# A change to a kernel

A Trainium2 kernel in raw Bass for eight cores. Each change is traced through the code before it is run; then its result is given, and at the end why.

## The inputs

From the reference program:

~~~python
D_MODEL = 1024
BATCH = 8
SEQ = 2048
DEPTH = 1
D_CONV = 1024
CONV_W = 3
N_HEADS = 16
HEAD_DIM = 64
N_KV = 4
GROUP = N_HEADS // N_KV
D_ATT = N_HEADS * HEAD_DIM
D_KV = N_KV * HEAD_DIM
CMP_LEN = 32
CMP_STRIDE = 16
CMP_HID = 128
SLC_LEN = 64
N_SEL = 8
WINDOW = 512
Q_BLOCK = 64
N_MIXERS = 2
NORM_EPS = 1e-6
SPLITS = (D_CONV, D_CONV, D_CONV, D_CONV,
          D_ATT,
          D_KV, D_KV, D_KV, D_KV, D_KV, D_KV,
          3 * N_HEADS,
          D_ATT,
          N_MIXERS * D_MODEL)
N_IN = 4 * D_CONV + 2 * D_ATT + 6 * D_KV + 3 * N_HEADS + N_MIXERS * D_MODEL
def setup_inputs(seed: int = 0) -> dict:
    key = jax.random.key(seed)
    ks = jax.random.split(key, 16)
    nrm = lambda k, shape, scale: jax.random.normal(k, shape, jnp.float32) * scale
    return {
        "x": nrm(ks[0], (BATCH, SEQ, D_MODEL), 1.0),
        "norm_w": 1.0 + nrm(ks[1], (DEPTH, D_MODEL), 0.02),
        "w_in": nrm(ks[2], (DEPTH, D_MODEL, N_IN), D_MODEL ** -0.5),
        "conv_w": nrm(ks[3], (DEPTH, CONV_W, D_CONV), CONV_W ** -0.5),
        "conv_b": nrm(ks[4], (DEPTH, D_CONV), 0.02),
        "cmp_pe_k": nrm(ks[5], (DEPTH, CMP_LEN, HEAD_DIM), 0.1),
        "cmp_pe_v": nrm(ks[6], (DEPTH, CMP_LEN, HEAD_DIM), 0.1),
        "cmp_w1_k": nrm(ks[7], (DEPTH, CMP_LEN * HEAD_DIM, CMP_HID), (CMP_LEN * HEAD_DIM) ** -0.5),
        "cmp_w2_k": nrm(ks[8], (DEPTH, CMP_HID, HEAD_DIM), CMP_HID ** -0.5),
        "cmp_w1_v": nrm(ks[9], (DEPTH, CMP_LEN * HEAD_DIM, CMP_HID), (CMP_LEN * HEAD_DIM) ** -0.5),
        "cmp_w2_v": nrm(ks[10], (DEPTH, CMP_HID, HEAD_DIM), CMP_HID ** -0.5),
        "w_proj_a": nrm(ks[11], (DEPTH, D_CONV, D_MODEL), D_CONV ** -0.5),
        "w_proj_b": nrm(ks[12], (DEPTH, D_ATT, D_MODEL), D_ATT ** -0.5),
        "w_out": nrm(ks[13], (DEPTH, D_MODEL, D_MODEL), D_MODEL ** -0.5),
        "final_norm_w": 1.0 + nrm(ks[14], (D_MODEL,), 0.02),
    }
~~~

## The kernel

This version passes the check below. Parts that the changes do not touch are left out, as marked.

~~~python
from collections import namedtuple
import ml_dtypes
import numpy as np
import concourse.bass as bass
import concourse.mybir as mybir
from concourse.bass_utils import run_bass_kernel_spmd
F32 = mybir.dt.float32
BF16 = mybir.dt.bfloat16
AF = mybir.ActivationFunctionType
ALU = mybir.AluOpType
D = 1024
T = 2048
NH = 16
NG = 4
HD = 64
N_IN = 9776
NEG = -30000.0
EPS = 1e-6
O_HA, O_B, O_C, O_ZA, O_Q = 0, 1024, 2048, 3072, 4096
O_KC, O_VC, O_KS, O_VS, O_KW, O_VW = 5120, 5376, 5632, 5888, 6144, 6400
O_GN, O_ZB, O_GM = 6656, 6704, 7728
NCMP = 127
def _bf16r(x):
    u = np.ascontiguousarray(x, dtype=np.float32).view(np.uint32).astype(np.uint64)
    r = ((u + 0x7FFF + ((u >> 16) & 1)) >> 16) << 16
    return (r & 0xFFFFFFFF).astype(np.uint32).view(np.float32)
def _consts():
    c = {}
    c["ident"] = np.eye(128, dtype=np.float32)
    k = np.arange(128)[:, None]
    t = np.arange(128)[None, :]
    c["tri"] = np.stack([np.where(k <= t, 0.0, NEG), np.where(k > t, 0.0, NEG)], 1).astype(np.float32)
    tt = np.arange(T)
    key = np.arange(T)
    alk = np.stack([np.ones(T), np.ones(T), 64.0 * (key // 64), 64.0 * (key // 64), key % 64, key % 64, 64.0 * (key // 64), key % 64]).astype(np.float32)
    E = NEG * (key[None, :] // 64 == np.arange(32)[:, None]).astype(np.float32)
# ... lines 37 to 43 left out
    c["kaug_c"] = np.tile(kc[:, :, None, :], (1, 1, NG, 1)).reshape(64, 4, NG * NCMP).astype(np.float32)
# ... lines 45 to 53 left out
        slo = _bf16r(np.float32(slopes[h] - shi).reshape(1))[0]
        slo2 = _bf16r(np.float32(np.float64(slopes[h]) - np.float64(shi) - np.float64(slo)).reshape(1))[0]
        qal[0, h], qal[1, h] = ahi, alo
        qal[2, h], qal[3, h], qal[4, h], qal[5, h] = shi, slo, shi, slo
        qal[6, h], qal[7, h] = slo2, slo2
    c["qal"] = qal
    cs = 16 * np.arange(NCMP)
    ce = cs + 31
    ss = 64 * np.arange(32)
    ov = ((cs[:, None] <= ss[None, :] + 63) & (ce[:, None] >= ss[None, :])).astype(np.float32)
    vcc = np.concatenate([np.ones((NCMP, 1), np.float32), ov], 1)
    c["vcc"] = np.tile(vcc[:, None, :], (1, NG, 1))
    cur = (tt // 64)[:, None]
    j = np.arange(32)[None, :]
    forced = (j == 0) | (j == cur) | (j == cur - 1)
    F = np.where(forced, 100.0, np.where(j <= cur, 0.0, -100.0)).astype(np.float32)
    c["fimp"] = np.ascontiguousarray(F.reshape(16, 128, 32).transpose(1, 0, 2))
    return {n: np.ascontiguousarray(a).astype(ml_dtypes.bfloat16) for n, a in c.items()}
_CONST_SHAPES = {"ident": [128, 128], "tri": [128, 2, 128], "kaug_s": [64, T], "kaug_w": [32, T],
                 "kaug_c": [64, 4, NG * NCMP], "stair": [32, T], "qal": [8, NH, T], "vcc": [NCMP, NG, 33],
                 "fimp": [128, 16, 32]}
_IN_SHAPES = {"x": [T, D], "w_in": [D, N_IN], "nw_b": [128, D], "conv_wT": [128, 8, 3], "conv_bT": [128, 8],
              "peT_k": [64, 64], "peT_v": [64, 64], "w1k": [2048, 128], "w1v": [2048, 128],
              "w2k": [128, 64], "w2v": [128, 64], "wpa": [D, D], "wpb": [D, D], "wo": [D, D], "fnw_b": [128, D]}
Step = namedtuple("Step", "n kind G g tg hl kt r i_lo i_hi first last unit c w")
Job = namedtuple("Job", "k seg kind a b i n slot")
CONV_UNITS = [0, 2, 2, 3, 0, 2, 2, 3, 0, 2, 2, 3, 1, 3, 3, 4]
O_CONV = {"h": O_HA, "c": O_C, "a": O_ZA, "b": O_B}
CONV_KINDS = "hcab"
def _plan_steps():
    segs, n, unit, c, w = {}, 0, 0, 0, 0
    def add(seg, kind, G, hl, kts):
        nonlocal n, unit, c, w
        tg = G % 4
        for kt in kts:
            r = kt - 4 * tg
            i_hi = min(3, r + 4) if kind == "w" else 3
            segs.setdefault(seg, []).append(
                Step(n, kind, G, G // 4, tg, hl, kt, r, 0 if kind == "c" else max(0, r), i_hi,
                     kt == kts[0], kt == kts[-1], unit, c, w))
            n += 1
        unit += 1
        if kind == "c":
            c += 1
        else:
            w += 1
    for hl in range(4):
        add(-1, "c", 0, hl, [0])
    for G in range(16):
        tg = G % 4
        for hl in range(4):
            add(G, "w", G, hl, list(range(max(0, 4 * tg - 4), 4 * tg + 4)))
        for hl in range(4):
            add(G, "s", G, hl, list(range(4 * tg + 4)))
            if G < 15:
                for nxt in ((0, 1), (2,), (3,), ())[hl]:
                    add(G, "c", G + 1, nxt, [0])
    return segs
def _parts(kind):
    return {"n": 1, "o": 2}.get(kind, 8)
def _plan_jobs(segs):
    by_seg = {-1: []}
    for tg in range(4):
        front = [("kc", p, tg) for p in range(4)]
        if tg < 3:
            front += [("Q", tg, 0), ("Q", tg, 1)]
        by_seg[-1] += front + [("K", 0, tg), ("V", 0, tg)]
    unit = 0
    for G in range(16):
        g, tg = G // 4, G % 4
        conv = []
        for _ in range(CONV_UNITS[G]):
            conv += [(kind, unit // 4, unit % 4) for kind in CONV_KINDS]
            unit += 1
        jobs = [("Q", G + 3, 0), ("Q", G + 3, 1)] if G + 3 < 16 else []
        jobs += conv
        if g + 1 < NG:
            jobs += [("K", g + 1, tg), ("V", g + 1, tg)]
        mid = len(jobs) // 2 if G < 15 else len(jobs)
        jobs[mid:mid] = [("z", G, 0), ("z", G, 1)]
        if G:
            jobs.insert((len(jobs) * 3) // 5, ("o", G - 1, 0))
        jobs.insert(2 if tg == 0 else 3, ("n", G, 0))
        by_seg[G] = jobs
    assert unit == 32
    out, count, quota = [], {}, []
    for seg in sorted(by_seg):
        steps = segs.get(seg, [])
        total = sum(_parts(kind) for kind, _, _ in by_seg[seg])
        given = [(total * (i + 1)) // len(steps) for i in range(len(steps))]
        if seg >= 0:
            quota += [g1 - g0 for g0, g1 in zip([0] + given, given)]
        else:
            quota += [0] * len(steps)
        done = 0
        for pos, (kind, a, b) in enumerate(by_seg[seg]):
            done += _parts(kind)
            at = -1 if seg < 0 else steps[[x >= done for x in given].index(True)].n
            n_front = len(by_seg[-1])
            k = len(out)
            slot = 2 + k % 4 if seg < 0 else 6 + (k - n_front) % 2
            out.append(Job(k, seg, kind, a, b, count.get(kind, 0), at, slot))
            count[kind] = count.get(kind, 0) + 1
    return out, quota
SEGS = _plan_steps()
STEPS = [s for seg in sorted(SEGS) for s in SEGS[seg]]
N_STEPS = len(STEPS)
JOBS, QUOTA = _plan_jobs(SEGS)
FRONT = [j for j in JOBS if j.seg < 0]
DENSE = [j for j in JOBS if j.seg >= 0]
JOB = {(j.kind, j.a, j.b): j for j in JOBS}
SEG_END = {seg: SEGS[seg][-1].n + 1 for seg in SEGS}
def build_nc():
    nc = bass.Bass("TRN2", target_bir_lowering=False)
    dr = {}
    for n, s in list(_IN_SHAPES.items()) + list(_CONST_SHAPES.items()):
        dr[n] = nc.dram_tensor(n, s, BF16 if n in _CONST_SHAPES else F32, kind="ExternalInput").ap()
    out_d = nc.dram_tensor("out", [T, D], F32, kind="ExternalOutput").ap()
    a_d = nc.dram_tensor("scr_a", [8, 128, T], BF16, kind="Internal").ap().rearrange("k p t -> p k t")
    b_d = nc.dram_tensor("scr_b", [8, 128, T], BF16, kind="Internal").ap().rearrange("k p t -> p k t")
# ... lines 174 to 177 left out
    PS = [nc.alloc_psum_tensor("psb%d" % i, [128, 512], F32) for i in range(8)]
    psbf = lambda i: PS[i][:, :].bitcast(BF16)
    total = 212000 // 32 * 32
    arena = nc.alloc_sbuf_tensor("s_arena", [128, total // 4], F32)
    base = nc.sbuf_base - total
    place = {"at": 0, "end": total}
    def ar(n, shp, dt):
        size = -(-int(np.prod(shp[1:])) * (4 if dt == F32 else 2) // 32) * 32
        t = nc.alloc_sbuf_tensor_at("s_" + n, shp, dt, offset=base + place["at"])
        place["at"] += size
        assert place["at"] <= place["end"], (n, place["at"], place["end"])
        return t
    hT = ar("hT", [128, 8, T], BF16)
    ident = ar("ident", [128, 128], BF16)
# ... lines 192 to 198 left out
    Q = ar("Q", [128, 4, T], BF16)
    at_V = place["at"]
    V2s = [ar("V2%d" % i, [128, 16, 2, 65], BF16) for i in range(2)]
# ... lines 202 to 207 left out
    tri = ar("tri", [128, 2, 128], BF16)
    gates = ar("gates", [128, 16, 48], F32)
    KC = ar("KC", [128, 4, NG * NCMP], BF16)
    VC = ar("VC", [NCMP, NG, 97], BF16)
# ... lines 212 to 253 left out
    xns = [nc.alloc_sbuf_tensor_at("s_xn%d" % i, [128, D], BF16, offset=base + at_u + 2048 * i) for i in range(4)]
    def wslot(n, off, shp):
        return nc.alloc_sbuf_tensor_at("s_" + n, shp, BF16, offset=base + off)
    at_wa = at_V + 2 * 4160
# ... lines 258 to 293 left out
    s_job = sem("dense_mm")
# ... lines 295 to 298 left out
    s_S, s_exp, s_pv, s_O = [sem(n) for n in ("scores", "exp", "pv", "O_unit")]
# ... lines 300 to 309 left out
    def wa_loads(i):
        return sum(4 if wa_blocks[m][0] == "KV" else 1 for m in range(i % 4, i + 1, 4))
    def wa_last_job(i):
        name = wa_blocks[i]
        if name == "KC":
            return JOB["kc", 1, 3]
        if name == "VC":
            return JOB["kc", 3, 3]
        kind, g = name
        return {"Q": JOB["Q", 4 * g + 3, 1], "KV": JOB["V", g, 3]}.get(kind) or JOB["z", 4 * g + 3, 1]
    def tcols(tg):
        return slice(tg * 512, (tg + 1) * 512)
    def read_out(j):
        return {"kc": (s_kce, j.i + 1), "Q": (s_q, 2 * j.i + 2), "K": (s_k, 2 * j.i + 2),
                "V": (s_v, j.i + 1), "z": (s_zs, j.i + 1), "n": (s_nq, 4 * j.i + 4), "o": (s_oT, j.i + 1),
                "h": (s_has, j.i + 1), "c": (s_u, j.i + 1), "a": (s_sz, j.i + 1), "b": (s_yb, j.i + 1)}[j.kind]
    def pe_transpose_x(tt):
        tensor.wait_ge(s_xn, tt + 1)
        if tt >= 2:
            tensor.wait_ge(s_hT, tt - 1)
        pv = psbf(tt % 2)
        for k in range(8):
            mm = tensor.transpose(pv[:, k * 128:(k + 1) * 128], xns[tt % 4][:, k * 128:(k + 1) * 128], ident[:, :])
        mm.then_inc(s_xT, 1)
    def pe_dense(jobs, ring):
        for pos, j in enumerate(jobs):
            bank = PS[j.slot]
            if pos >= ring:
                tensor.wait_ge(*read_out(jobs[pos - ring]))
                if jobs[pos - ring].kind == "kc":
                    tensor.wait_ge(s_kco, jobs[pos - ring].i + 1)
            elif j.seg == 0 and pos < 2:
                tensor.wait_ge(s_gat, 2)
            if j.kind in ("kc", "Q", "K"):
                if j.kind == "kc":
                    (slot, _), c0, tg = wa_at[("KC", "VC")[j.a // 2]], 128 * (j.a % 2), j.b
                    tensor.wait_ge(l_wa[slot], 16)
                elif j.kind == "Q":
                    (slot, _), c0, tg = wa_at["Q", j.a // 4], 128 * j.b, j.a % 4
                    tensor.wait_ge(l_wa[slot], 16 * wa_loads(wa_blocks.index(("Q", j.a // 4))))
                else:
                    (slot, _), c0, tg = wa_at["KV", j.a], 0, j.b
                    tensor.wait_ge(l_wa[slot], 16 * wa_loads(wa_blocks.index(("KV", j.a))))
                for k in range(8):
                    mm = tensor.matmul(bank[:, :], wa[slot][:, k, c0:c0 + 128], hT[:, k, tcols(tg)], start=(k == 0), stop=(k == 7))
                    if k == 7:
                        mm.then_inc(s_job, 1)
                    yield
            elif j.kind == "V":
                slot = wa_at["KV", j.a][0]
                for i in range(4):
                    t0 = j.b * 512 + i * 128
                    for k in range(8):
                        mm = tensor.matmul(bank[:, 128 * i:128 * (i + 1)], hT[:, k, t0:t0 + 128], wa[slot][:, k, 128:256],
                                           start=(k == 0), stop=(k == 7))
                        if i == 3 and k == 7:
                            mm.then_inc(s_job, 1)
                        if k % 4 == 3:
                            yield
            elif j.kind == "z":
                slot = wa_at["Z", j.a // 4][0]
                tensor.wait_ge(l_wa[slot], 16 * wa_loads(wa_blocks.index(("Z", j.a // 4))))
                for i in range(2):
                    t0 = (j.a % 4) * 512 + j.b * 256 + i * 128
                    for k in range(8):
                        mm = tensor.matmul(bank[:, 256 * i:256 * (i + 1)], hT[:, k, t0:t0 + 128], wa[slot][:, k, :],
                                           start=(k == 0), stop=(k == 7))
                        if i == 1 and k == 7:
                            mm.then_inc(s_job, 1)
                        if k % 2 == 1:
                            yield
            elif j.kind == "n":
                tensor.wait_ge(s_sel, j.a + 1)
                for i in range(4):
                    mm = tensor.transpose(psbf(j.slot)[0:32, i * 128:(i + 1) * 128], negws[j.a % 2][:, i, :], ident[:, :])
                mm.then_inc(s_job, 1)
                yield
            elif j.kind == "o":
                for i in range(4):
                    tensor.wait_ge(s_ob, 4 * j.a + i + 1)
                    for c in range(2):
                        mm = tensor.transpose(psbf(j.slot)[:, c * 512 + i * 128:c * 512 + (i + 1) * 128],
                                              obts[i][:, c * 128:(c + 1) * 128], ident[:, :])
                    if i == 3:
                        mm.then_inc(s_job, 1)
                    if i % 2 == 1:
                        yield
            else:
                s = 4 * (j.a % 2) + CONV_KINDS.index(j.kind)
                tensor.wait_ge(l_wc[s], 16 * (j.a // 2 + 1))
                for k in range(8):
                    mm = tensor.matmul(bank[:, :], wc[s][:, k, :], hT[:, k, tcols(j.b)], start=(k == 0), stop=(k == 7))
                    if k == 7:
                        mm.then_inc(s_job, 1)
                    yield
    def pe_front():
        tensor.wait_ge(l_id, 16)
        for tt in range(4):
            pe_transpose_x(tt)
        dense = pe_dense(FRONT, 4)
        for tg in range(4):
            n_jobs = len([j for j in FRONT if j.b == tg and j.kind != "Q" or j.a == tg and j.kind == "Q"])
            tensor.wait_ge(s_hT, 4 * tg + 4)
            for q in range(4):
                for _ in range(8 * (n_jobs * (q + 1) // 4 - n_jobs * q // 4)):
                    next(dense)
                if tg < 3:
                    pe_transpose_x(4 * tg + 4 + q)
            if tg == 0:
                tensor.wait_ge(l_gn, 16)
# ... lines 420 to 424 left out
    def pe_compress():
# ... lines 426 to 430 left out
        tensor.wait_ge(s_v, 4)
        for which, (w1, pe_) in enumerate(((w1k, pek), (w1v, pev))):
            for p in range(32):
                mm = tensor.matmul(PS[4 + which][:, 0:2], w1[:, p, :], pe_[:, 2 * p:2 * p + 2], start=(p == 0), stop=(p == 31))
            mm.then_inc(s_pb, 1)
        def second(e):
            tensor.wait_ge(s_hid, e + 1)
            if e >= 2:
                tensor.wait_ge(s_kcv, e - 1)
            if e % 2 == 0:
                tensor.matmul(PS[2][0:64, 0:NCMP], w2k[:, :], hids[0][:, 0:NCMP], start=True, stop=True).then_inc(s_c2, 1)
            else:
                tensor.matmul(PS[3][0:NCMP, 0:64], hids[1][:, 0:NCMP], w2v[:, :], start=True, stop=True).then_inc(s_c2, 1)
        for e in range(8):
            src, w1 = ((kcTs, w1k), (vcTs, w1v))[e % 2]
            for p in range(32):
                mm = tensor.matmul(PS[e % 2][:, 0:NCMP], w1[:, p, :], src[e // 2][:, p:p + 16 * (NCMP - 1) + 1:16],
                                   start=(p == 0), stop=(p == 31))
            mm.then_inc(s_cm, 1)
            if e:
                second(e - 1)
        second(7)
    def pe_scores(s):
        bank, q0 = PS[s.n % 3], s.tg * 512
        if s.kind == "c":
            m = 32 * s.tg + 31
            mm = tensor.matmul(bank[0:m, :], KC[:, s.tg, s.g * NCMP:s.g * NCMP + m], Q[:, s.hl, q0:q0 + 512], start=True, stop=True)
        else:
            if s.kind == "s" and s.first:
                tensor.wait_ge(s_nq, 4 * s.G + s.hl + 1)
            c0, c1 = s.i_lo * 128, (s.i_hi + 1) * 128
            up = s.r >= 0
            lo = s.kind == "w" and 0 <= s.r + 4 <= 3
            K, rows = (KSs[s.g % 2], 128) if s.kind == "s" else (KWs[s.g % 2], 96)
            mm = tensor.matmul(bank[:, c0:c1], K[0:rows, s.kt * 128:(s.kt + 1) * 128], Q[0:rows, s.hl, q0 + c0:q0 + c1],
                               start=True, stop=not (up or lo))
            if up:
                mm = tensor.matmul(bank[:, s.r * 128:(s.r + 1) * 128], ident[:, :], tri[:, 0, :], start=False, stop=True)
            if lo:
                mm = tensor.matmul(bank[:, (s.r + 4) * 128:(s.r + 5) * 128], ident[:, :], tri[:, 1, :], start=False, stop=True)
        mm.then_inc(s_S, 1)
    def pe_pv(s):
        tensor.wait_ge(s_exp, s.n + 1)
        P, acc = Pbs[s.n % 4], PS[3 + s.unit % 3]
        if s.first and s.unit >= 3:
            old = [o for o in STEPS if o.unit == s.unit - 3 and o.last][0]
            if old.kind == "c":
                tensor.wait_ge(s_ci, old.c + 1)
            else:
                tensor.wait_ge(s_O, old.w + 1)
        if s.kind == "c":
            m = 32 * s.tg + 31
            for i in range(4):
                mm = tensor.matmul(acc[:, i * 97:(i + 1) * 97], P[0:m, i * 128:(i + 1) * 128], VC[0:m, s.g, :], start=True, stop=True)
        else:
            vb = 0 if s.kind == "s" else 1
            for i in range(s.i_lo, s.i_hi + 1):
                mm = tensor.matmul(acc[:, i * 65:(i + 1) * 65], P[:, i * 128:(i + 1) * 128], V2s[s.g % 2][:, s.kt, vb, :],
                                   start=(s.first and i == s.i_lo), stop=(s.kt == 4 * s.tg + i), skip_group_check=True)
        mm.then_inc(s_pv, 1)
    def pe_attention():
        tensor.wait_ge(s_kcv, 8)
        tensor.wait_ge(l_kcvc, 16 * 2)
        tensor.wait_ge(l_cst, 16 * 4)
        tensor.wait_ge(l_aug, 16 * 4)
        tensor.wait_ge(s_zero, 4)
        tensor.wait_ge(s_pbe, 2)
        tensor.wait_ge(s_q, 12)
        tensor.wait_ge(l_q[0], 16 * 2)
        dense = pe_dense(DENSE, 2)
        for s in STEPS:
            if s.G < 15 and s.kind == "w" and s.first and s.hl == 0:
                tensor.wait_ge(l_q[(s.G + 1) % 4], 16 * 2 * ((s.G + 1) // 4 + 1))
                tensor.wait_ge(s_q, 4 * (s.G + 2))
            if s.kind == "w" and s.first and s.hl == 0 and s.tg == 0:
                tensor.wait_ge(s_k, 8 * (s.g + 1))
                tensor.wait_ge(s_v, 4 * (s.g + 1))
            pe_scores(s)
            for _ in range(QUOTA[s.n]):
                next(dense)
            if s.n >= 2:
                pe_pv(STEPS[s.n - 2])
        pe_pv(STEPS[-2])
        pe_pv(STEPS[-1])
    def pe_out(tt, banks):
        tensor.wait_ge(s_mix, 8 * (tt // 4 + 1))
        if tt == 0:
            tensor.wait_ge(l_wo, 16 * 2)
        if 1 <= tt <= 12:
            tensor.wait_ge(s_xadd, 2 * tt)
        for hf in range(2):
            for k in range(8):
                mm = tensor.matmul(PS[banks[hf]][:, :], mixs[(tt // 4) % 2][:, k, (tt % 4) * 128:(tt % 4 + 1) * 128], wos[hf][:, k, :],
                                   start=(k == 0), stop=(k == 7))
        mm.then_inc(s_po, 1)
    def pe_tail():
        tensor.wait_ge(s_exp, N_STEPS)
        tensor.wait_ge(s_O, 128)
        for j in DENSE[-2:]:
            tensor.wait_ge(*read_out(j))
        it = 0
        for tg in range(4):
            for c in range(8):
                for q, (blk, evac) in enumerate(((0, s_sg0), (2, s_m), (1, s_sg1), (3, s_mb))):
                    m = 4 * it + q
                    if m >= 6:
                        tensor.wait_ge((s_sg0, s_m, s_sg1, s_mb)[(m - 6) % 4], (m - 6) // 4 + 1)
                    if tg == 0 and c % 2 == 0:
                        tensor.wait_ge(l_wt[4 * (c // 2) + blk], 16)
                    if c == 0 and q == 1:
                        tensor.wait_ge(l_a[tg % 2], 16 * (tg // 2 + 1))
                    if c == 0 and q == 3:
                        tensor.wait_ge(l_b[tg % 2], 16 * (tg // 2 + 1))
                    for k in range(8):
# ... lines 545 to 548 left out
                it += 1
                if tg == 0 and c == 3:
                    tensor.wait_ge(s_oT, 15)
                    for i in range(4):
                        tensor.wait_ge(s_ob, 60 + i + 1)
                        for cc in range(2):
                            mm = tensor.transpose(psbf(6)[:, cc * 512 + i * 128:cc * 512 + (i + 1) * 128],
                                                  obts[i][:, cc * 128:(cc + 1) * 128], ident[:, :])
                    mm.then_inc(s_job, 1)
                    tensor.wait_ge(s_oT, 16)
                if tg and c % 2 == 1:
                    pe_out(4 * (tg - 1) + c // 2, (6, 7))
        tensor.wait_ge(s_mix, 32)
        for i, banks in enumerate(((6, 7), (0, 1), (2, 3), (4, 5))):
            pe_out(12 + i, banks)
    def act_square(tt):
        scalar.wait_ge(l_x[tt % 4], 16 * (tt // 4 + 1))
        scalar.activation(junk[:, :], xts[tt % 4][:, :], AF.Square, scale=1.0 / 32, accum_out=stat[:, tt:tt + 1]).then_inc(s_ms, 1)
        scalar.wait_ge(s_ms, tt + 1)
        scalar.activation(stat[:, 16 + tt:17 + tt], stat[:, tt:tt + 1], AF.Sqrt, bias=EPS).then_inc(s_rt, 1)
    def act_hT(tt):
        if tt + 3 < 16:
            act_square(tt + 3)
        scalar.wait_ge(s_xT, tt + 1)
        scalar.copy(hT[:, :, tt * 128:(tt + 1) * 128], psbf(tt % 2).rearrange("p (k t) -> p k t", k=8)).then_inc(s_hT, 1)
    def act_job(j):
        if j.kind in ("K", "V", "n", "o", "c", "b"):
            return
        scalar.wait_ge(s_job, j.k + 1)
        if j.kind == "kc":
            dst = (kcTs, vcTs)[j.a // 2][2 * (j.a % 2) + 1]
            scalar.copy(dst[:, tcols(j.b)], PS[j.slot][64:128, :]).then_inc(s_kco, 1)
        elif j.kind == "Q":
            for h in range(2):
                scalar.activation(Q[0:64, 2 * j.b + h, tcols(j.a % 4)], PS[j.slot][64 * h:64 * h + 64, :], AF.Copy, scale=0.125).then_inc(s_q, 1)
        elif j.kind == "z":
            if j.i >= 2:
                scalar.wait_ge(s_zs, j.i - 1)
            scalar.activation(zth[j.i % 2][:, :], PS[j.slot][:, :], AF.Tanh, scale=0.5).then_inc(s_zt, 1)
        elif j.kind == "h":
            if j.i >= 2:
                scalar.wait_ge(s_u, j.i - 1)
            scalar.copy(has[j.i % 2][:, :], PS[j.slot][:, :]).then_inc(s_has, 1)
        elif j.kind == "a":
            if j.i >= 2:
                scalar.wait_ge(s_oa, j.i - 1)
            scalar.activation(sz[j.i % 2][:, :], PS[j.slot][:, :], AF.Tanh, scale=0.5).then_inc(s_st, 1)
    def front_jobs(tg):
        return [j for j in FRONT if (j.a if j.kind == "Q" else j.b) == tg]
    def act_front():
        for tt in range(3):
# ... lines 600 to 602 left out
        for tg in range(4):
            jobs = front_jobs(tg)
            for q in range(4):
                for j in jobs[len(jobs) * q // 4:len(jobs) * (q + 1) // 4]:
                    act_job(j)
                if tg < 3:
                    act_hT(4 * tg + 4 + q)
        for hf in range(2):
            scalar.wait_ge(s_gn, 8 * hf + 8)
            scalar.activation(gates[:, 8 * hf:8 * hf + 8, :], PS[6 + hf][:, 0:384].rearrange("p (t c) -> p t c", t=8),
                              AF.Sigmoid).then_inc(s_gat, 1)
    def act_compress():
        for which in range(2):
            scalar.wait_ge(s_pb, which + 1)
            scalar.copy(stat[:, 48 + which:49 + which], PS[4 + which][:, 0:1]).then_inc(s_pbe, 1)
        scalar.wait_ge(s_pbe, 2)
        for e in range(8):
            scalar.wait_ge(s_cm, e + 1)
            if e >= 2:
                scalar.wait_ge(s_c2, e - 1)
            scalar.activation(hids[e % 2][:, 0:NCMP], PS[e % 2][:, 0:NCMP], AF.Silu, bias=stat[:, 48 + e % 2:49 + e % 2]).then_inc(s_hid, 1)
    def act_attention():
        pos = 0
        for s in STEPS:
            scalar.wait_ge(s_S, s.n + 1)
            P, bank = Pbs[s.n % 4], PS[s.n % 3]
            if s.kind == "c":
                m = 32 * s.tg + 31
                scalar.activation(P[0:m, :], bank[0:m, :], AF.Exp).then_inc(s_exp, 1)
            else:
                c0, c1 = s.i_lo * 128, (s.i_hi + 1) * 128
                scalar.activation(P[:, c0:c1], bank[:, c0:c1], AF.Exp).then_inc(s_exp, 1)
            while pos < len(DENSE) and DENSE[pos].n < s.n:
                act_job(DENSE[pos])
                pos += 1
        for j in DENSE[pos:]:
            act_job(j)
    def act_tail():
        scalar.wait_ge(s_oa, 32)
        scalar.wait_ge(s_zs, 32)
        def mean_square(tt):
            scalar.wait_ge(s_xadd, 2 * tt + 2)
            scalar.activation(junk2[:, :], xr[tt % 3][:, :], AF.Square, scale=1.0 / 32, accum_out=stat[:, 50 + tt:51 + tt]).then_inc(s_fs, 1)
            scalar.wait_ge(s_fs, tt + 1)
            scalar.activation(stat[:, 70 + tt:71 + tt], stat[:, 50 + tt:51 + tt], AF.Sqrt, bias=EPS).then_inc(s_fq, 1)
        it = 0
        for tg in range(4):
            for c in range(8):
                p = it % 2
                scalar.wait_ge(s_pt, 4 * it + 1)
                if it >= 2:
                    scalar.wait_ge(s_mix, it - 1)
                scalar.activation(sgs[p][0][:, :], PS[(4 * it) % 6][:, :], AF.Sigmoid).then_inc(s_sg0, 1)
                scalar.wait_ge(s_pt, 4 * it + 3)
                scalar.activation(sgs[p][1][:, :], PS[(4 * it + 2) % 6][:, :], AF.Sigmoid).then_inc(s_sg1, 1)
                it += 1
                if tg and c % 2 == 0 and (tg > 1 or c):
                    mean_square(4 * (tg - 1) + c // 2 - 1)
        for tt in range(11, 16):
            mean_square(tt)
    def dve_xn(tt):
        vector.wait_ge(s_rt, tt + 1)
        vector.reciprocal(stat[:, 32 + tt:33 + tt], stat[:, 16 + tt:17 + tt]).then_inc(s_rs, 1)
        vector.wait_ge(s_rs, tt + 1)
        if tt >= 4:
            vector.wait_ge(s_xT, tt - 3)
        vector.scalar_tensor_tensor(out=xns[tt % 4][:, :], in0=xts[tt % 4][:, :], scalar=stat[:, 32 + tt:33 + tt],
                                    in1=nwb[:, :], op0=ALU.mult, op1=ALU.mult).then_inc(s_xn, 1)
    def dve_job(j):
        if j.kind == "Q":
            return
        if j.kind == "z":
            vector.wait_ge(s_zt, j.i + 1)
            if j.a >= 2:
                vector.wait_ge(s_ob, 4 * (j.a - 1))
            vector.scalar_tensor_tensor(out=zsil[j.a % 2][:, 2 * j.b:2 * j.b + 2, :], in0=zth[j.i % 2].rearrange("p (i c) -> p i c", i=2),
                                        scalar=1.0, in1=PS[j.slot][:, :].rearrange("p (i c) -> p i c", i=2),
                                        op0=ALU.add, op1=ALU.mult).then_inc(s_zs, 1)
            return
        if j.kind == "h":
            return
        if j.kind == "a":
            vector.wait_ge(s_st, j.i + 1)
            vector.scalar_tensor_tensor(out=sz[j.i % 2][:, :], in0=sz[j.i % 2][:, :], scalar=1.0, in1=PS[j.slot][:, :],
                                        op0=ALU.add, op1=ALU.mult).then_inc(s_sz, 1)
            return
        vector.wait_ge(s_job, j.k + 1)
        if j.kind == "kc":
            dst = (kcTs, vcTs)[j.a // 2][2 * (j.a % 2)]
            vector.tensor_copy(dst[:, tcols(j.b)], PS[j.slot][0:64, :]).then_inc(s_kce, 1)
        elif j.kind == "K":
            vector.tensor_copy(KSs[j.a % 2][0:64, tcols(j.b)], PS[j.slot][0:64, :]).then_inc(s_k, 1)
            vector.tensor_copy(KWs[j.a % 2][0:64, tcols(j.b)], PS[j.slot][64:128, :]).then_inc(s_k, 1)
        elif j.kind == "V":
            vector.tensor_copy(V2s[j.a % 2][:, 4 * j.b:4 * j.b + 4, :, 0:64],
                               PS[j.slot][:, :].rearrange("p (i b d) -> p i b d", i=4, b=2)).then_inc(s_v, 1)
        elif j.kind == "n":
            for hl in range(4):
                vector.tensor_copy(Q[96:128, hl, tcols(j.a % 4)], psbf(j.slot)[0:32, 0:512]).then_inc(s_nq, 1)
        elif j.kind == "o":
            dve_obt(j.a, j.slot)
        elif j.kind == "c":
            o, ct, p = 2 + j.b * 512, j.a, j.i % 2
            vector.wait_ge(s_has, j.i + 1)
            vector.tensor_tensor(u[:, o:o + 512], PS[j.slot][:, :], has[p][:, :], op=ALU.mult).then_inc(s_u, 1)
            vector.wait_ge(s_u, j.i + 1)
            if j.i >= 2:
                vector.wait_ge(s_oa, j.i - 1)
            vector.tensor_scalar(y[p][:, :], u[:, o:o + 512], cwT[:, ct, 2:3], cbT[:, ct:ct + 1], op0=ALU.mult, op1=ALU.add).then_inc(s_y0, 1)
            vector.wait_ge(s_y0, j.i + 1)
            vector.scalar_tensor_tensor(out=y[p][:, :], in0=u[:, o - 1:o + 511], scalar=cwT[:, ct, 1:2], in1=y[p][:, :],
                                        op0=ALU.mult, op1=ALU.add).then_inc(s_y1, 1)
            vector.wait_ge(s_y1, j.i + 1)
            vector.scalar_tensor_tensor(out=y[p][:, :], in0=u[:, o - 2:o + 510], scalar=cwT[:, ct, 0:1], in1=y[p][:, :],
                                        op0=ALU.mult, op1=ALU.add).then_inc(s_y2, 1)
        elif j.kind == "b":
            p = j.i % 2
            vector.wait_ge(s_y2, j.i + 1)
            vector.tensor_tensor(y[p][:, :], PS[j.slot][:, :], y[p][:, :], op=ALU.mult).then_inc(s_yb, 1)
            vector.wait_ge(s_yb, j.i + 1)
            vector.wait_ge(s_sz, j.i + 1)
            if j.i >= 3:
                vector.wait_ge(t_a[j.i % 3], 16 * (j.i // 3))
            vector.tensor_tensor(oas[j.i % 3][:, :], y[p][:, :], sz[p][:, :], op=ALU.mult).then_inc(s_oa, 1)
    def dve_obt(G, slot):
        if G >= 2:
            vector.wait_ge(t_b[G % 2], 16 * (G // 2))
        vector.tensor_copy(obs[G % 2][:, :, :], psbf(slot).rearrange("p (j t) -> p j t", j=2)).then_inc(s_oT, 1)
# ... lines 731 to 736 left out
        for tg in range(4):
# ... lines 738 to 749 left out
    def dve_compress():
        vector.wait_ge(l_kcvc, 16 * 2)
        for g in range(NG):
            vector.wait_ge(s_c2, 2 * g + 1)
            vector.tensor_copy(KC[0:64, :, g * NCMP:(g + 1) * NCMP],
                               PS[2][0:64, 0:NCMP].unsqueeze(1).to_broadcast([64, 4, NCMP])).then_inc(s_kcv, 1)
            vector.wait_ge(s_c2, 2 * g + 2)
            vector.tensor_copy(VC[:, g, 0:64], PS[3][0:NCMP, 0:64]).then_inc(s_kcv, 1)
    def dve_cmp(s):
        c, acc = s.c, PS[3 + s.unit % 3][:, 0:388].rearrange("p (i c) -> p i c", i=4)
        vector.wait_ge(s_pv, s.n + 1)
        if s.G >= 2:
            vector.wait_ge(s_pr, 4 * (s.G - 1))
        vector.tensor_copy(O_sts[s.G % 2][:, 0, :, s.hl, :], acc[:, :, 0:65]).then_inc(s_oc, 1)
        vector.tensor_scalar(rsc[:, 0:4], acc[:, :, 64], 1e-30, None, op0=ALU.max).then_inc(s_r1, 1)
        vector.wait_ge(s_r1, c + 1)
        vector.reciprocal(rsc[:, 4:8], rsc[:, 0:4]).then_inc(s_r2, 1)
        vector.wait_ge(s_r2, c + 1)
        share = rsc[:, 4:8].unsqueeze(2).to_broadcast([128, 4, 32])
        dst = impacc if s.hl == 0 else impt
        vector.tensor_tensor(dst[:, :, :], acc[:, :, 65:97], share, op=ALU.mult).then_inc(s_ci, 1)
        if s.hl:
            vector.wait_ge(s_ci, c + 1)
            if s.hl > 1:
                vector.wait_ge(s_im, 3 * s.G + s.hl - 1)
            vector.tensor_tensor(impacc[:, :, :], impacc[:, :, :], impt[:, :, :], op=ALU.add).then_inc(s_im, 1)
        if s.hl == 3:
            vector.wait_ge(s_im, 3 * s.G + 3)
            vector.tensor_tensor(impm[:, :, :], impacc[:, :, :], fimp[:, 4 * s.tg:4 * s.tg + 4, :], op=ALU.add).then_inc(s_impm, 1)
            vector.wait_ge(s_impm, s.G + 1)
            for i in range(4):
                vector.max(top8[:, i, :], impm[:, i, :]).then_inc(s_top, 1)
            vector.wait_ge(s_top, 4 * s.G + 4)
            vector.tensor_tensor(negws[s.G % 2][:, :, :], impm[:, :, :], top8[:, :, 7:8].to_broadcast([128, 4, 32]),
                                 op=ALU.is_lt).then_inc(s_sel, 1)
    def dve_unit(s):
        vector.wait_ge(s_pv, s.n + 1)
        if s.G >= 2:
            vector.wait_ge(s_pr, 4 * (s.G - 1))
        O_st = O_sts[s.G % 2]
        vector.tensor_copy(O_st[:, 1 if s.kind == "s" else 2, :, s.hl, :],
                           PS[3 + s.unit % 3][:, 0:260].rearrange("p (i c) -> p i c", i=4)).then_inc(s_O, 1)
        if s.kind == "s" and s.hl == 3:
            vector.wait_ge(s_O, s.w + 1)
            vector.wait_ge(s_oc, 4 * s.G + 4)
            vector.tensor_scalar(coef[:, :, :, :], O_st[:, :, :, :, 64], 1e-30, None, op0=ALU.max).then_inc(s_cf1, 1)
            vector.wait_ge(s_cf1, s.G + 1)
            if s.G:
                vector.wait_ge(s_pr, 4 * s.G)
            vector.reciprocal(coef2[:, :, :, :], coef[:, :, :, :]).then_inc(s_cf2, 1)
            vector.wait_ge(s_cf2, s.G + 1)
            vector.tensor_tensor(coef2[:, :, :, :], coef2[:, :, :, :],
                                 gates[:, 4 * s.tg:4 * s.tg + 4, 12 * s.g:12 * s.g + 12].rearrange("p i (h b) -> p b i h", b=3),
                                 op=ALU.mult).then_inc(s_cf3, 1)
    def dve_attention():
        vector.memset(u[:, 0:2], 0.0).then_inc(s_cw, 1)
        vector.wait_ge(s_cw, 4)
        pos = 0
        for n in range(2, N_STEPS + 2):
            while pos < len(DENSE) and DENSE[pos].n <= n - 2:
                dve_job(DENSE[pos])
                pos += 1
            s = STEPS[n - 2]
            if s.kind == "c":
                dve_cmp(s)
            elif s.last:
                dve_unit(s)
        for j in DENSE[pos:]:
            dve_job(j)
    def dve_residual(tt):
        banks = (6, 7) if tt < 13 else (2 * (tt - 13), 2 * (tt - 13) + 1)
        vector.wait_ge(s_po, tt + 1)
        vector.wait_ge(l_xr[tt % 3], 16 * (tt // 3 + 1))
        for hf in range(2):
            cols = slice(hf * 512, (hf + 1) * 512)
            vector.tensor_tensor(xr[tt % 3][:, cols], PS[banks[hf]][:, :], xr[tt % 3][:, cols], op=ALU.add).then_inc(s_xadd, 1)
    def dve_final(tt):
        vector.wait_ge(s_fq, tt + 1)
        vector.reciprocal(stat[:, 90 + tt:91 + tt], stat[:, 70 + tt:71 + tt]).then_inc(s_fr, 1)
        vector.wait_ge(s_fr, tt + 1)
        vector.wait_ge(s_xadd, 2 * tt + 2)
        if tt >= 2:
            vector.wait_ge(t_out[tt % 2], 16 * (tt // 2))
        vector.scalar_tensor_tensor(out=os_[tt % 2][:, :], in0=xr[tt % 3][:, :], scalar=stat[:, 90 + tt:91 + tt], in1=fnw[:, :],
                                    op0=ALU.mult, op1=ALU.mult).then_inc(s_fo, 1)
    def dve_tail():
        vector.wait_ge(l_fnw, 16)
        it = 0
        for tg in range(4):
            for c in range(8):
# ... lines 840 to 849 left out
                vector.wait_ge(s_mb, it + 1)
                if it >= 16 and c == 0:
                    vector.wait_ge(s_po, 4 * (tg - 1))
                vector.tensor_tensor(mixs[tg % 2][:, c, :], ms[p][:, :], sgs[p][1][:, :], op=ALU.add).then_inc(s_mix, 1)
                it += 1
                if tg == 0 and c == 3:
                    vector.wait_ge(s_job, len(JOBS) + 1)
                    dve_obt(15, 6)
                if tg and c % 2 == 0 and (tg > 1 or c):
                    dve_final(4 * (tg - 1) + c // 2 - 2) if 4 * (tg - 1) + c // 2 >= 2 else None
                    dve_residual(4 * (tg - 1) + c // 2 - 1)
        for tt in range(11, 16):
# ... lines 862 to 864 left out
    def load_wa(i):
        name = wa_blocks[i]
        if i >= 4:
            gpsimd.wait_ge(s_job, wa_last_job(i - 4).k + 1)
        if name in ("KC", "VC"):
            off = O_KC if name == "KC" else O_VC
            gpsimd.dma_start(out=wa[i % 4][:, :, :], in_=wv["w_in"][:, :, off:off + 256]).then_inc(l_wa[i % 4], 16)
        elif name[0] == "KV":
            for q, off in enumerate((O_KS, O_KW, O_VS, O_VW)):
                off += 64 * name[1]
                gpsimd.dma_start(out=wa[i % 4][:, :, 64 * q:64 * q + 64], in_=wv["w_in"][:, :, off:off + 64]).then_inc(l_wa[i % 4], 16)
        else:
            off = (O_Q if name[0] == "Q" else O_ZB) + 256 * name[1]
            gpsimd.dma_start(out=wa[i % 4][:, :, :], in_=wv["w_in"][:, :, off:off + 256]).then_inc(l_wa[i % 4], 16)
    def load_conv(ct):
        for i, kind in enumerate(CONV_KINDS):
            s = 4 * (ct % 2) + i
            if ct >= 2:
                gpsimd.wait_ge(s_job, JOB[kind, ct - 2, 3].k + 1)
            off = O_CONV[kind] + 128 * ct
            gpsimd.dma_start(out=wc[s][:, :, :], in_=wv["w_in"][:, :, off:off + 128]).then_inc(l_wc[s], 16)
    def load_tail(i):
        cp, kind = i // 4, i % 4
        src, off = (("w_in", O_GM), ("w_in", O_GM + D), ("wpa", 0), ("wpb", 0))[kind]
        gpsimd.dma_start(out=wt[i][:, :, :], in_=wv[src][:, :, off + 256 * cp:off + 256 * cp + 256]).then_inc(l_wt[i], 16)
    def pool_front():
        load_wa(0)
# ... lines 892 to 908 left out
    def pool_combine(G):
        O_st, tg = O_sts[G % 2], G % 4
        gpsimd.wait_ge(s_cf3, G + 1)
        for i in range(4):
# ... lines 913 to 920 left out
            gpsimd.tensor_tensor(o4[:, :], prod[:, 0, :, :].rearrange("p h d -> p (h d)"),
                                 prod[:, 1, :, :].rearrange("p h d -> p (h d)"), op=ALU.add).then_inc(s_o1, 1)
            gpsimd.wait_ge(s_o1, n + 1)
            gpsimd.tensor_tensor(o4[:, :], o4[:, :], prod[:, 2, :, :].rearrange("p h d -> p (h d)"), op=ALU.add).then_inc(s_o2, 1)
            gpsimd.wait_ge(s_o2, n + 1)
            gpsimd.wait_ge(s_zs, 2 * G + i // 2 + 1)
            if G:
                gpsimd.wait_ge(s_job, JOB["o", G - 1, 0].k + 1)
            gpsimd.tensor_tensor(obts[i][:, :], o4[:, :], zsil[G % 2][:, i, :], op=ALU.mult).then_inc(s_ob, 1)
    def pool_attention():
        for G in range(16):
# ... lines 932 to 948 left out
            if G == 13:
                gpsimd.wait_ge(s_job, JOB["Q", 15, 1].k + 1)
                load_tail(5)
        gpsimd.wait_ge(s_job, JOB["z", 15, 1].k + 1)
        gpsimd.wait_ge(s_y2, 32)
        for i in range(6, 13):
# ... lines 955 to 963 left out
    def sp_qaug(G):
        s = G % 4
        if G >= 4:
            sync.wait_ge(s_S, SEG_END[G - 4])
        sync.dma_start(out=Q[96:128, :, tcols(s)], in_=dr["stair"][:, tcols(s)].unsqueeze(1).to_broadcast([32, 4, 512])).then_inc(l_q[s], 16)
        sync.dma_start(out=Q[64:72, :, tcols(s)], in_=dr["qal"][:, 4 * (G // 4):4 * (G // 4) + 4, tcols(s)]).then_inc(l_q[s], 16)
    def sp_front():
        def load_x(tt):
            if tt >= 4:
                sync.wait_ge(s_xn, tt - 3)
            sync.dma_start(out=xts[tt % 4][:, :], in_=xv[tt]).then_inc(l_x[tt % 4], 16)
        sync.dma_start(out=ident[:, :], in_=dr["ident"]).then_inc(l_id, 16)
        load_x(0)
        sync.dma_start(out=nwb[:, :], in_=dr["nw_b"]).then_inc(l_nw, 16)
        for tt in range(1, 5):
            load_x(tt)
        sync.dma_start(out=tri[:, :, :], in_=dr["tri"]).then_inc(l_cst, 16)
        sync.dma_start(out=fimp[:, :, :], in_=dr["fimp"]).then_inc(l_cst, 16)
        sync.dma_start(out=cwT[:, :, :], in_=dr["conv_wT"]).then_inc(l_cst, 16)
# ... lines 983 to 991 left out
        for G in range(3):
            sp_qaug(G)
    def sp_attention():
        for G in range(16):
            if G + 3 < 16:
                sp_qaug(G + 3)
            for j in DENSE:
                if j.seg == G and j.kind == "b":
                    sync.wait_ge(s_oa, j.i + 1)
                    sync.dma_start(out=a_d[:, j.a, tcols(j.b)], in_=oas[j.i % 3][:, :]).then_inc(t_a[j.i % 3], 16)
                elif j.seg == G and j.kind == "o":
                    sp_store_b(j.a)
    def sp_store_b(G):
        sync.wait_ge(s_oT, G + 1)
        sync.dma_start(out=b_d[:, 2 * (G // 4):2 * (G // 4) + 2, tcols(G % 4)], in_=obs[G % 2][:, :, :]).then_inc(t_b[G % 2], 16)
    def sp_load_b(tg):
        sync.wait_ge(t_b[tg % 2], 16 * (6 + tg // 2 + 1))
        if tg >= 2:
            sync.wait_ge(s_pt, 32 * (tg - 1))
        sync.dma_start(out=tbs[tg % 2][:, :, :], in_=b_d[:, :, tcols(tg)]).then_inc(l_b[tg % 2], 16)
    def sp_load_a(tg):
        for i in range(3):
            sync.wait_ge(t_a[i], 16 * len(range(i, 32, 3)))
        if tg >= 2:
            sync.wait_ge(s_pt, 32 * (tg - 1))
        sync.dma_start(out=tas[tg % 2][:, :, :], in_=a_d[:, :, tcols(tg)]).then_inc(l_a[tg % 2], 16)
    def sp_tail():
        def load_x(tt):
            if tt >= 3:
                sync.wait_ge(s_fo, tt - 2)
            sync.dma_start(out=xr[tt % 3][:, :], in_=xv[tt]).then_inc(l_xr[tt % 3], 16)
        def store(tt):
            sync.wait_ge(s_fo, tt + 1)
            sync.dma_start(out=ov[tt], in_=os_[tt % 2][:, :]).then_inc(t_out[tt % 2], 16)
# ... lines 1026 to 1055 left out
_NC_CACHE = {}
# ... lines 1057 to 1088 left out
~~~

## The check

Each version is built for the chip and then run in the instruction-level simulator with its race detector on. The run must end, and the outputs must be finite and agree with the reference within bounds. A version can fail by a data race, a semaphore race, a deadlock, NaN or inf, wrong values, a read of memory that it has not written, or a refusal by the build. The simulator fills memory that was never written with NaN and refuses most reads of bytes that still belong to an earlier tile.

## Change 1, to the kernel above

~~~diff
--- before.py
+++ after.py
@@ -75,22 +75,25 @@
 _IN_SHAPES = {"x": [T, D], "w_in": [D, N_IN], "nw_b": [128, D], "conv_wT": [128, 8, 3], "conv_bT": [128, 8],
               "peT_k": [64, 64], "peT_v": [64, 64], "w1k": [2048, 128], "w1v": [2048, 128],
               "w2k": [128, 64], "w2v": [128, 64], "wpa": [D, D], "wpb": [D, D], "wo": [D, D], "fnw_b": [128, D]}
-Step = namedtuple("Step", "n kind G g tg hl kt r i_lo i_hi first last unit c w")
+Step = namedtuple("Step", "n kind G g tg hl pieces width first last unit c w")
+Piece = namedtuple("Piece", "kt r lo hi off")
 Job = namedtuple("Job", "k seg kind a b i n slot")
 CONV_UNITS = [0, 2, 2, 3, 0, 2, 2, 3, 0, 2, 2, 3, 1, 3, 3, 4]
 O_CONV = {"h": O_HA, "c": O_C, "a": O_ZA, "b": O_B}
 CONV_KINDS = "hcab"
 def _plan_steps():
     segs, n, unit, c, w = {}, 0, 0, 0, 0
-    def add(seg, kind, G, hl, kts):
+    def add(seg, kind, G, hl, banks):
         nonlocal n, unit, c, w
         tg = G % 4
-        for kt in kts:
-            r = kt - 4 * tg
-            i_hi = min(3, r + 4) if kind == "w" else 3
+        for pos, rs in enumerate(banks):
+            pieces, off = [], 0
+            for r in rs:
+                lo, hi = (0, 3) if kind == "c" else (max(0, r), min(3, r + 4) if kind == "w" else 3)
+                pieces.append(Piece(4 * tg + r, r, lo, hi, off))
+                off += 128 * (hi - lo + 1)
             segs.setdefault(seg, []).append(
-                Step(n, kind, G, G // 4, tg, hl, kt, r, 0 if kind == "c" else max(0, r), i_hi,
-                     kt == kts[0], kt == kts[-1], unit, c, w))
+                Step(n, kind, G, G // 4, tg, hl, tuple(pieces), off, pos == 0, pos == len(banks) - 1, unit, c, w))
             n += 1
         unit += 1
         if kind == "c":
@@ -98,16 +101,16 @@
         else:
             w += 1
     for hl in range(4):
-        add(-1, "c", 0, hl, [0])
+        add(-1, "c", 0, hl, [(0,)])
     for G in range(16):
         tg = G % 4
         for hl in range(4):
-            add(G, "w", G, hl, list(range(max(0, 4 * tg - 4), 4 * tg + 4)))
+            add(G, "w", G, hl, [(-1,), (0,), (-4, 1), (-3, 2), (-2, 3)] if tg else [(0,), (1, 3), (2,)])
         for hl in range(4):
-            add(G, "s", G, hl, list(range(4 * tg + 4)))
+            add(G, "s", G, hl, [(r,) for r in range(-4 * tg, 1)] + [(1, 3), (2,)])
             if G < 15:
                 for nxt in ((0, 1), (2,), (3,), ())[hl]:
-                    add(G, "c", G + 1, nxt, [0])
+                    add(G, "c", G + 1, nxt, [(0,)])
     return segs
 def _parts(kind):
     return {"n": 1, "o": 2}.get(kind, 8)
@@ -458,16 +461,17 @@
         else:
             if s.kind == "s" and s.first:
                 tensor.wait_ge(s_nq, 4 * s.G + s.hl + 1)
-            c0, c1 = s.i_lo * 128, (s.i_hi + 1) * 128
-            up = s.r >= 0
-            lo = s.kind == "w" and 0 <= s.r + 4 <= 3
             K, rows = (KSs[s.g % 2], 128) if s.kind == "s" else (KWs[s.g % 2], 96)
-            mm = tensor.matmul(bank[:, c0:c1], K[0:rows, s.kt * 128:(s.kt + 1) * 128], Q[0:rows, s.hl, q0 + c0:q0 + c1],
-                               start=True, stop=not (up or lo))
-            if up:
-                mm = tensor.matmul(bank[:, s.r * 128:(s.r + 1) * 128], ident[:, :], tri[:, 0, :], start=False, stop=True)
-            if lo:
-                mm = tensor.matmul(bank[:, (s.r + 4) * 128:(s.r + 5) * 128], ident[:, :], tri[:, 1, :], start=False, stop=True)
+            for p in s.pieces:
+                up = p.r >= 0
+                lo = s.kind == "w" and 0 <= p.r + 4 <= 3
+                c1 = p.off + 128 * (p.hi - p.lo + 1)
+                mm = tensor.matmul(bank[:, p.off:c1], K[0:rows, p.kt * 128:(p.kt + 1) * 128],
+                                   Q[0:rows, s.hl, q0 + 128 * p.lo:q0 + 128 * (p.hi + 1)], start=True, stop=not (up or lo))
+                if up:
+                    mm = tensor.matmul(bank[:, p.off:p.off + 128], ident[:, :], tri[:, 0, :], start=False, stop=True)
+                if lo:
+                    mm = tensor.matmul(bank[:, c1 - 128:c1], ident[:, :], tri[:, 1, :], start=False, stop=True)
         mm.then_inc(s_S, 1)
     def pe_pv(s):
         tensor.wait_ge(s_exp, s.n + 1)
@@ -484,9 +488,11 @@
                 mm = tensor.matmul(acc[:, i * 97:(i + 1) * 97], P[0:m, i * 128:(i + 1) * 128], VC[0:m, s.g, :], start=True, stop=True)
         else:
             vb = 0 if s.kind == "s" else 1
-            for i in range(s.i_lo, s.i_hi + 1):
-                mm = tensor.matmul(acc[:, i * 65:(i + 1) * 65], P[:, i * 128:(i + 1) * 128], V2s[s.g % 2][:, s.kt, vb, :],
-                                   start=(s.first and i == s.i_lo), stop=(s.kt == 4 * s.tg + i), skip_group_check=True)
+            for p in s.pieces:
+                for i in range(p.lo, p.hi + 1):
+                    at = p.off + 128 * (i - p.lo)
+                    mm = tensor.matmul(acc[:, i * 65:(i + 1) * 65], P[:, at:at + 128], V2s[s.g % 2][:, p.kt, vb, :],
+                                       start=(s.first and p.off == 0 and i == p.lo), stop=(s.last and i == p.hi), skip_group_check=True)
         mm.then_inc(s_pv, 1)
     def pe_attention():
         tensor.wait_ge(s_kcv, 8)
@@ -630,8 +636,7 @@
                 m = 32 * s.tg + 31
                 scalar.activation(P[0:m, :], bank[0:m, :], AF.Exp).then_inc(s_exp, 1)
             else:
-                c0, c1 = s.i_lo * 128, (s.i_hi + 1) * 128
-                scalar.activation(P[:, c0:c1], bank[:, c0:c1], AF.Exp).then_inc(s_exp, 1)
+                scalar.activation(P[:, 0:s.width], bank[:, 0:s.width], AF.Exp).then_inc(s_exp, 1)
             while pos < len(DENSE) and DENSE[pos].n < s.n:
                 act_job(DENSE[pos])
                 pos += 1
~~~

### Trace

1. The hunks in order.
 - `Step`/`Piece`: fields `kt r i_lo i_hi` become `pieces width`. Each piece carries its key tile, query range and column offset in the bank.
 - `_plan_steps`: a step may hold two key tiles in one score bank. The order of tiles changes, and there are fewer steps per unit. `n`, `first`, `last`, `unit`, `c`, `w` keep their roles. `_plan_jobs` is not edited, but it reads `len(steps)`.
 - `pe_scores`: banks PS[0..2], one start group per piece, `tri` added at the piece's offset.
 - `pe_pv`: banks PS[3..5], P columns taken from `p.off`, changed start/stop.
 - `act_attention`: exp over `0:s.width`.

2. Shapes of the pieces. For "w" with tg>0, (-4,1) gives 128+384=512 columns, (-3,2) gives 256+256=512, and (-2,3) gives 384+128=512. (-1,) and (0,) give 512 each. For "s", (1,3) gives 384+128=512 and (2,) gives 256. No step passes 512 fp32 columns, one bank. The set -4..3 is covered once for "w" and -4tg..3 once for "s".

3. Does the second piece's `start=True` spoil the first piece? The Trainium skill's PSUM page says `first_mm` clears bits over the bank and not data. The first piece's `tri` matmul is issued before the second piece's start, so nothing is added to the first piece afterwards. The second piece sets its own bits, and its `tri` then adds. `up` needs r>=0 and `lo` needs r<0, so a piece never takes both masks. For r=-3, `bank[:, c1 - 128:c1]` is query block 1, which is r+4. The values stand. Some columns get no `stop` of their own, as in r=-3; the skill gives `last_mm` no hardware effect.

4. PV accumulation. The first step of each unit is (-1,), (0,) or (-4tg,), all covering i=0..3. Its start at i=0 clears the bank, so i=1..3 overwrite with clear bits and every later piece adds. `at = p.off + 128 * (i - p.lo)` matches the score layout: for r=3 in (-2,3), off is 384 and i is 3, giving 384..512.

5. Score bank and P reuse. Before `pe_scores(n)`, `pe_pv(n-3)` has waited `s_exp` for n-2, so bank n%3 has been read. The exp of step n waits `s_S`, which follows pv(n-3) in matmul order, so `Pbs[n%4]` is free. Nothing open there.

6. `old.last` in `pe_pv` still selects one step per unit. For "c", `[(0,)]` gives one step that is both first and last; its scores use `s.tg` and its pv uses fixed blocks. Closed.

7. Fewer steps raise the dense parts per step. Does ring 2 of `pe_dense` still fit? At iteration x the PE issues scores(x), then `QUOTA` parts, then pv(x-2). A job starting there waits `read_out(jobs[pos - ring])`. DVE reaches a job whose `n` is m only after the units that end before m, because of `DENSE[pos].n <= n - 2` and the in-order `dve_cmp`/`dve_unit`. If such a unit ends at e, pv(e) must already be issued, so e <= x-3 is needed. ACT reaches its job after exp(m+1), so it needs x >= m+1.

8. Segment 0. 12 "w" steps, 12 "s" steps and 4 "c" steps make 28, with 49 parts. Jobs are Q,Q,n,z,z,K,V. Q1 ends at part 16, local step 9; the first z begins at part 18, step 10. Q is read by ACT, and scores(10) precede the wait, so it passes. n ends at step 9; the first "s" step, 12, waits `s_nq`. DVE needs pv(8), issued at iteration 10. Also fine. The other jobs lie eight parts apart.

9. Segment G=1, steps. "w" has 5 steps × 4 heads: local 0..19, ends at 4, 9, 14, 19. "s" has 7 steps per head: hl 0 is 20..26, then "c" steps 27 and 28, then hl 1 at 29..35, "c" 36, hl 2 at 37..43, "c" 44, hl 3 at 45..51. Total 52. The old plan had 68.

10. Segment G=1, jobs. Q,Q, eight conv jobs, K,V make 12; z,z go in at 6; `(len(jobs) * 3) // 5` with 14 is 8, so "o" lands right after the second z; "n" goes in at 3. The list is Q,Q,h,n,c,a,b,z,z,o,h,c,a,b,K,V. Part sums are 8, 16, 24, 25, 33, 41, 49, 57, 65, 67, 75, … 115.

11. n's neighbourhood: h ends at part 24, step 10, and c begins at part 26, step 11. h is read by ACT, and x=m+1 suffices.

12. o's neighbourhood: o has only two parts, so the next h follows closely behind the second z. given[28] = 115·29//52 = 64, given[29] = 3450//52 = 66, given[30] = 3565//52 = 68. The second z ends at part 65, so its `n` is local 29. h begins at part 68, in iteration 30. Its `pos - 2` is the second z, so the PE waits `s_zs` >= 4 (z jobs 0, 1 in segment 0, 2, 3 here).

13. Can DVE give that `s_zs`? Job z has m=29, so it is taken after step 28, a "c" step. `dve_cmp` begins `vector.wait_ge(s_pv, s.n + 1)` and needs pv(28). The PE issues pv(28) by `pe_pv(STEPS[s.n - 2])` in iteration 30, after the `next(dense)` calls. Only pv(27), from iteration 29, has been issued when the PE reaches the wait.

14. Is there another way out? `s_zs` is incremented only in `dve_job` for z, on DVE. `s_pv` is incremented only in `pe_pv`. ACT's tanh can run after exp(30), but DVE stands earlier in its stream. The PE waits on DVE and DVE waits on the PE, whatever the timing. Here e=28 and x=30, so e <= 27 fails.

15. Old plan for comparison: 68 steps, with the second z at step ceil(65·68/115)-1 = 38 and the h start at ceil(68·68/115)-1 = 40. The last unit end before 38 was 31, so pv was long issued. The cycle comes from this change.

16. Remaining place, G=12: 67 parts over 28 steps. The second z starts at step 15 after the first z ends at 13, and the preceding unit end is 11; that holds. Partly left-out bodies such as `pool_combine` do not enter the cycle of step 13.

17. Weighing: the score packing and the PV starts hold up in value and order. The waits in segment 1 close a certain PE–DVE cycle at local step 30, before any output is written. An unseen builder check on accumulation groups remains a lesser possibility. The forecast is a deadlock.

Verdict before the run: it deadlocks (chance of passing: 4 in 100).

### Result

The version deadlocked.

~~~text
DeadlockException: Deadlock detected!
simulate(): machine quiescent with 5 timeline(s) still parked — deadlock:
  Core 0: PE waits for DVE, DVE waits for PE.
  Core 0: PE is stuck at I-1908 (EventSemaphore, just before kernel.py:404): zsil (Sem176) is 3 and must be >= 4. DVE I-15198 (TensorScalarPtr, kernel.py:683) would add 1, but comes 11 instructions after I-15187, where DVE is stuck; 28 more instructions would add to it.
  Core 0: DVE is stuck at I-15187 (EventSemaphore, just before kernel.py:768): pv (Sem196) is 60 and must be >= 61. PE I-1916 (Matmult, kernel.py:488) would add 1, but comes 8 instructions after I-1908, where PE is stuck; 867 more instructions would add to it.
  Core 0: ACT is stuck at I-12576 (EventSemaphore, just before kernel.py:639): scores (Sem194) is 63 and must be >= 64. PE I-1917 (Matmult, kernel.py:469) would add 1, but comes 9 instructions after I-1908, where PE is stuck; 864 more instructions would add to it.
  Core 0: PL is stuck at I-17728 (EventSemaphore, just before kernel.py:921): ocoef (Sem208) is 1 and must be >= 2. DVE I-15267 (TensorTensor, kernel.py:806) would add 1, but comes 80 instructions after I-15187, where DVE is stuck; 14 more instructions would add to it.
  Core 0: SP is stuck at I-18547 (EventSemaphore, just before kernel.py:1011): obT (Sem178) is 0 and must be >= 1. DVE I-15200 (TensorCopy, kernel.py:735) would add 1, but comes 13 instructions after I-15187, where DVE is stuck; 15 more instructions would add to it.
~~~

## Trying a fix

Steps 12 to 14 found it: PE wants zsil 4, DVE wants pv 61, pv(28) of segment 1. G=5, 9, 13 repeat it; G=13 also starts b at 11 after a at 10. Issuing `pe_pv` before the dense parts permits e <= x-2, which all these places meet.

~~~diff
--- before.py
+++ after.py
@@ -513,8 +513,8 @@
                 tensor.wait_ge(s_v, 4 * (s.g + 1))
             pe_scores(s)
+            if s.n >= 2:
+                pe_pv(STEPS[s.n - 2])
             for _ in range(QUOTA[s.n]):
                 next(dense)
-            if s.n >= 2:
-                pe_pv(STEPS[s.n - 2])
         pe_pv(STEPS[-2])
         pe_pv(STEPS[-1])
~~~

At local step 30 pv(28) now precedes the wait for z; at G=13, pv(9) precedes the wait for a at step 11. ACT needs only scores already issued. The moved `pe_pv` waits on older exps and on a unit three back, and its banks 3 to 5 are apart from the dense banks 6 and 7. The other short gaps, around n and o, leave enough steps. Left-out Pool waits and a later value fault remain risks. A pass is likely. Chance of passing: 88 in 100.

The patched version passed the check.

The run confirms that the patched version ends in the simulator and that its values agree; it was not run on a chip. The swap cures the circular wait and takes back nothing of the packing. The dense parts of iteration x now come after `pe_pv(STEPS[s.n - 2])`, and no longer stand between the scores of x and its exp wait. The added place in G=13 rests on recounting, since no run stopped there.

## Why change 1 failed

A ring wait in `pe_dense` is safe only if the PV matmuls of each unit end that DVE must pass before the awaited job are already issued. Fewer steps with unchanged `_parts` bring that wait too near, most of all after "o" with its two parts. With `next(dense)` first, the unit must end by x-3.

The first kernel had the same order of calls and was protected by spacing: there z had step 38, the "h" step 40, and the last unit end before them was 31.

G=13 has a second tight place, around "n". It has no Q jobs, so "a" stands before "n" and ends at part 24, step 10; b starts at part 26, step 11. Behind the unit end at step 9, DVE's `s_sz` would have needed a PV not yet issued.

A chip would hang too: the Trainium skill's page on hangs names unsatisfiable semaphore waits.

The trace in hindsight. The forecast was right. Steps 12 and 13 decided it, and they hold. Step 16 is wrong to treat G=12 as the one remaining place: G=5, 9 and 13 also have 115 parts over 52 steps, with the second z ending at part 65 and the job two later starting at part 68. For G=12 itself the place does hold. Step 11 looks at "n" in G=1, where an "h" read by ACT precedes it; in G=13 it is an "a", whose `s_sz` comes from DVE, and the margin is gone there too. The failing run stopped before any of these segments. The doubt in step 17 about a builder check on accumulation groups is settled, since the failing version reached the simulator and the patched version, which keeps the same start and stop flags, passed. Step 16 sets `pool_combine`, which is partly left out, aside; the cycle does not pass through it.

To carry over. When a change merges steps that also pace interleaved jobs, recount for each ring wait, in every segment, which accumulator reads the other engine must finish first, and whether the matmuls for them are issued before that wait; short jobs such as "o" and "n" are the tight places.
